# A change to a kernel

A Trainium2 kernel in raw Bass. Each change is traced through the code before it is run; then its result is given, and at the end why.

## The inputs

From the reference program:

~~~python
D_MODEL = 1024
BATCH = 1
SEQ = 512
DEPTH = 2
GRID_W = 64
NA_HEADS = 8
NA_HEAD_DIM = 64
NA_WIN_ROWS = 8
NA_WIN_COLS = 16
MLA_HEADS = 8
MLA_Q_RANK = 256
MLA_KV_RANK = 128
MLA_NOPE_DIM = 64
MLA_ROPE_DIM = 32
MLA_V_DIM = 64
ROPE_THETA = 10000.0
D_FF = 4 * D_MODEL
Q_BLOCK = 128
NORM_EPS = 1e-6
NA_WIDTH = NA_HEADS * NA_HEAD_DIM
MLA_WIDTH = MLA_HEADS * MLA_V_DIM
IN_SIZES = (NA_WIDTH, NA_WIDTH, NA_WIDTH, MLA_Q_RANK, MLA_KV_RANK, MLA_ROPE_DIM, 2 * D_MODEL)
IN_COLS = sum(IN_SIZES)
RPB_ROWS = 2 * NA_WIN_ROWS - 1
RPB_COLS = 2 * NA_WIN_COLS - 1
DEPTH_2 = 1
HEAD_DIM = 64
MIX_WIDTH = D_MODEL
GROUP_WIDTH = MIX_WIDTH // 4
CONV_WIDTH = 3
POOL_WINDOWS = (2, 4, 8, 16)
POOL_GROUP = GROUP_WIDTH // len(POOL_WINDOWS)
DSA_HEADS = GROUP_WIDTH // HEAD_DIM
IDX_HEADS = 8
IDX_DIM = 64
DSA_TOPK_MAX = 256
MOBA_HEADS = GROUP_WIDTH // HEAD_DIM
MOBA_BLOCK = 256
MOBA_TOPB_MAX = 3
REL_BUCKETS = 32
REL_MAX_DIST = 128
N_ATTN_HEADS = DSA_HEADS + MOBA_HEADS
def setup_inputs(seed=0):
    out = dict(first_inputs(seed))
    for name, value in second_inputs(seed + 1).items():
        if name != "x":
            out[name + "_2"] = value
    return out
def setup_inputs(seed=0):
    import zlib
    import numpy as np
    out = dict(_drawn_inputs(seed))
    spreads = {}
    factors = {'b_gate': 8.0,
     'rpb': 7.759,
     'g_q': 8.0,
     'g_kv': 3.471,
     'pool_scale_2': 3.005,
     'g_ple_2': 23.337}
    for name, (base, spread) in spreads.items():
        noise = np.random.default_rng([zlib.crc32(name.encode()), seed]).standard_normal(out[name].shape)
        drawn = base * np.exp(spread * noise) if base else spread * noise
        out[name] = __import__('jax').numpy.asarray(drawn.astype(out[name].dtype))
    for name, factor in factors.items():
        out[name] = (out[name] * factor).astype(out[name].dtype)
    return out
~~~

## The kernel

This version passes the check below. Parts that the changes do not touch are left out, as marked.

~~~python
from collections import Counter
from contextlib import ExitStack, contextmanager
import numpy as np
import concourse.bass as bass
from concourse import mybir
F32 = mybir.dt.float32
F32R = mybir.dt.float32r
I32 = mybir.dt.int32
ALU = mybir.AluOpType
ACT = mybir.ActivationFunctionType
AX = mybir.AxisListType
P = 128
D = 1024
S = 512
KT = D // P
TT = S // P
DEPTH = 2
CH = 2048
NEG = -1.0e30
TAKEN = -3.0e38
EPS = 1e-6
ROWS, COLS = 8, 64
NAH = MLAH = 8
HD = 64
C_Q, C_K, C_V, C_CQ, C_CKV, C_UQ, C_UKV = 0, 2, 4, 6, 7, 8, 9
C_GNA, C_BNA, C_GMLA, C_BMLA, C_OUT, C_FF = 10, 14, 16, 20, 22, 26
FFJ = 4
C_LAYER = C_FF + 8 * FFJ
C2_Z, C2_VI, C2_OUT, C2_GU, C2_DOWN, C2_PG, C2_PP, C2_END = 0, 10, 13, 17, 39, 55, 59, 60
H2T = 22
N_CHUNK = DEPTH * C_LAYER + C2_END
ADA_PRO = 4
ADA_LAY = 4
V_GMIX, V_GMLP, V_BG, V_GQ, V_GKV, NV1 = 0, 8, 16, 32, 34, 35
W_GF, W_PRE, W_PS, W_CW, W_MPOST, W_FPRE, W_FPOST, W_PLE, NV2 = 0, 8, 16, 18, 24, 32, 40, 48, 56
M_SHA, M_SCA, M_GA, M_SHM, M_SCM, M_GM = (NV1 + 8 * i for i in range(6))
class View:
    def __init__(self, eng, made, per, entered):
        self.eng, self.made, self.per, self.entered = eng, made, per, entered
        self.n = Counter()
        self.p = Counter()
        self.l = None
        self.j = None
        self.last = False
    def value(self, name, n):
        prologue, layer, ff = self.per.get(name, (0, 0, 0))
        if self.l is not None:
            n = self.l * (layer + FFJ * ff) + (prologue + n)
        if self.j is not None:
            n = n + self.j * ff
        return n
    def next(self, name, k=1, unit=1):
        self.n[name] += k * unit
        return self.value(name, self.n[name])
    def count(self, name, k):
        return self.value(name, self.n[name] + k)
    def skip(self, name, k=1):
        self.n[name] += k
    def own(self, name):
        return self.value(name, self.p[name])
    def tick(self, name, unit=1):
        frame = 0 if self.l is None else 3 if self.last else 2 if self.j is not None else 1
        self.made[name][frame] += unit
        self.p[name] += unit
        return unit
    @contextmanager
    def layers(self):
        self.n, self.p = Counter(), Counter()
        with self.eng.Fori(0, DEPTH) as l:
            self.l = l
            yield
        self.n, self.p = Counter(), Counter()
        self.l = DEPTH
        self.last = True
    @contextmanager
    def ff(self):
        n0, p0 = Counter(self.n), Counter(self.p)
        self.eng.sem_inc(self.entered)
        with self.eng.Fori(0, FFJ) as j:
            self.j = j
            yield
        self.j = None
        self.n, self.p = n0, p0
        for name, (_, _, ff) in self.per.items():
            self.n[name] += FFJ * ff
            self.p[name] += FFJ * ff
SIGNALS = """
ada2_seen ada2_scaled x_in consts_in pos_in c_sig ang_ready sin_done vec_ready lin_full lin_out sq_ready sq_used
std_ready scaled_ready hi_ready act_ready x_ready vodd_in bias_in s_full max_ready exp_done
p_ready pt_full pt_copied pv_done o_copied permuted rope_done osplit_hi osplit_ready merged_ready
square_ready small2_in rel_ready rel_out wide_in ix_full ix_relu ix_used ya_ready pool_d o_hi
prod_ready p_in dve_chain fin_out sum_step ada2_used acc_ready vec2_ready half_used bias_step
""".split()
def build(nc, per, a, out):
    made = {n: [0, 0, 0, 0] for n in SIGNALS}
    with ExitStack() as ctx:
        def sem(name):
            return ctx.enter_context(nc.semaphore(name))
        x_in = sem("x_in")
        consts_in = sem("consts_in")
        pos_in = sem("pos_in")
        c_sig = sem("c_sig")
        ang_ready = sem("ang_ready")
        sin_done = sem("sin_done")
        vec_ready = sem("vec_ready")
        lin_full = sem("lin_full")
        lin_out = sem("lin_out")
        sq_ready = sem("sq_ready")
        sq_used = sem("sq_used")
# ... lines 110 to 142 left out
        dve_chain = sem("dve_chain")
        fin_out = sem("fin_out")
        sems = dict(osplit_ready=osplit_ready, act_ready=act_ready, o_copied=o_copied)
        raw_landed = [sem(f"raw_landed{k}") for k in range(2)]
        ada_landed = [sem(f"ada_landed{k}") for k in range(KT)]
        ada2_landed = [sem(f"ada2_landed{k}") for k in range(2)]
        ada_used = sem("ada_used")
        ada_sum = sem("ada_sum")
        ada_full = sem("ada_full")
        ada_taken = sem("ada_taken")
        cact_ready = sem("cact_ready")
        sum_step = sem("sum_step")
        ada2_scaled = sem("ada2_scaled")
        ada2_seen = sem("ada2_seen")
        ada2_used = sem("ada2_used")
        acc_ready = sem("acc_ready")
        vec2_ready = sem("vec2_ready")
        bias_step = sem("bias_step")
        half_used = sem("half_used")
        w_hi = sem("w_hi")
        w_split = sem("w_split")
        mlp_entered = sem("mlp_entered")
        top = [nc.sbuf_base + (-nc.sbuf_base) % 64]
        def fixed(name, shape, dt=F32):
            t = nc.alloc_sbuf_tensor_at(name, [P] + shape, dt, offset=top[0])
            top[0] += (4 * int(np.prod(shape)) + 31) // 32 * 32
            return t
# ... lines 170 to 172 left out
        raw = fixed("raw", [2, CH])
        whi = fixed("whi", [2, CH], F32R)
        wlo = fixed("wlo", [2, CH], F32R)
# ... lines 176 to 191 left out
        cact = fixed("cact", [KT])
        modraw = fixed("modraw", [32])
# ... lines 194 to 201 left out
        def at(name, kb, shape, dt=F32):
            off = arena0 + int(kb * 1024)
            assert off + 4 * int(np.prod(shape)) <= arena_end, (name, kb, arena0, arena_end)
            return nc.alloc_sbuf_tensor_at(name, [P] + shape, dt, offset=off)
        ada = at("ada", 0, [KT, D])
        acc = at("acc", 62, [2, D])
# ... lines 208 to 214 left out
        o_na = at("o_na", 0, [4, S])
        o_mla = at("o_mla", 8, [4, S])
        QT = at("QT", 16, [4, S])
# ... lines 218 to 222 left out
        p_sb = at("p_sb", 64, [4, S])
        pt_sb = at("pt_sb", 72, [2, S])
        s_sb = at("s_sb", 76, [2, S])
        ada2 = at("ada2", 80, [2, D])
        acc_na = at("acc_na", 8, [D])
        acc_mla = at("acc_mla", 56, [D])
# ... lines 229 to 273 left out
        ps = ctx.enter_context(nc.psum_tensor("ps", [P, 8, 512], F32))
        B_S, B_T, B_O, B_N = 2, 4, 6, 7
        relscr = nc.dram_tensor("relscr", (8, 640), F32).ap()
        def backward(t, o, n):
            a0 = t[:]
            return bass.AP(tensor=a0.tensor, offset=a0.offset + o, ap=[list(a0.ap[0]), [-1, n]])
        na_units, mla_units, b2_units = [], [], []
# ... lines 281 to 307 left out
        def rpb_rows(l, h):
            o = a["rpb_rev"][bass.ds(l, 1), h]
            return bass.AP(tensor=o.tensor, offset=o.offset + 33, ap=[[1, 16], [48, 8], [1, 384]])
        def rel_wide(h):
            return bass.AP(tensor=relscr.tensor, offset=640 * h, ap=[[1, P], [1, S]])
        block = ctx.enter_context(nc.Block())
        @block.sync
        def _(sp):
            v = View(sp, made, per, mlp_entered)
            xv = a["x"].rearrange("o (r c) d -> (o c) r d", r=ROWS)
            for t in range(TT):
                sp.dma_start(xin[:, t, :], xv[16 * t:16 * t + 16]).then_inc(x_in, v.tick("x_in", 16))
            for dst, src in ((ident, "ident"), (ones, "ones"), (namask, "namask"), (vec1, "vec1"),
                             (vec2, "vec2"), (modf, "bada"), (cT, "cT"), (invf, "invf")):
                sp.dma_start(dst if dst is modf else dst[:], a[src]).then_inc(consts_in, v.tick("consts_in", 16))
            sp.dma_start(posi[:], a["positions"].broadcast_to((P, S))).then_inc(pos_in, v.tick("pos_in", 16))
            for k in range(KT):
                sp.dma_start(ada[:, k, :], a["w_ada"][k]).then_inc(ada_landed[k], 16)
            for k in range(2):
                sp.dma_start(raw[:, k, :], a["w_stream"][k]).then_inc(raw_landed[k], 16)
            with sp.Fori(1, ADA_PRO) as i:
                for k in range(KT):
                    sp.wait_ge(ada_used, KT * i + (k + 1 - KT))
                    sp.dma_start(ada[:, k, :], a["w_ada"][bass.ds(KT * i + k, 1)]
                                 .rearrange("o p f -> (o p) f")).then_inc(ada_landed[k], 16)
            with sp.Fori(1, N_CHUNK // 2) as i:
                for k in range(2):
                    sp.wait_ge(w_split, 2 * i + (k - 1))
                    sp.dma_start(raw[:, k, :], a["w_stream"][bass.ds(2 * i + k, 1)]
                                 .rearrange("o p f -> (o p) f")).then_inc(raw_landed[k], 16)
        @block.gpsimd
        def _(pool):
            v = View(pool, made, per, mlp_entered)
            def split_lo(c, n):
                pool.wait_ge(w_hi, n + 1)
                nc.gpsimd.tensor_tensor(wlo[:, c % 2, :], raw[:, c % 2, :],
                                        whi[:, c % 2, :].bitcast(F32),
                                        ALU.subtract).then_inc(w_split, 1)
            def split_pairs(pairs, first):
                with pool.Fori(0, pairs) as i:
                    for k in range(2):
                        split_lo(k, 2 * i + (first + k))
            def modulation(acc, first):
                for h in range(KT * first, KT * (first + 2)):
                    k = h % KT
                    pool.wait_ge(ada2_landed[h % 2], v.l * (8 * KT * ADA_LAY) + 16 * (h // 2 + 1))
                    pool.sem_inc(ada2_seen, v.tick("ada2_seen"))
                    if k == 0:
                        if h > KT * first:
                            pool.wait_ge(lin_full, v.next("lin_full"))
                            pool.sem_inc(ada2_seen, v.tick("ada2_seen"))
                        ins = nc.gpsimd.tensor_scalar(acc[:], ada2[:, h % 2, :], cact[:, k:k + 1],
                                                      None, ALU.mult)
                    else:
                        nc.gpsimd.tensor_scalar(ada2[:, h % 2, :], ada2[:, h % 2, :],
                                                cact[:, k:k + 1], None,
                                                ALU.mult).then_inc(ada2_scaled, v.tick("ada2_scaled"))
                        pool.wait_ge(ada2_scaled, v.own("ada2_scaled"))
                        ins = nc.gpsimd.tensor_tensor(acc[:], ada2[:, h % 2, :], acc[:], ALU.add)
                    ins.then_inc(ada2_used, v.tick("ada2_used"))
                    pool.wait_ge(ada2_used, v.own("ada2_used"))
                    if k == KT - 1:
                        pool.sem_inc(acc_ready, v.tick("acc_ready"))
            before, between = C_CQ + 2, C_UKV + 3
            with v.layers():
                for c in range(before):
                    split_lo(c, v.l * C_LAYER + c)
                v.skip("lin_full", 16)
                modulation(acc_na, 0)
                for c in range(before, between):
                    split_lo(c, v.l * C_LAYER + c)
                v.skip("lin_full", 1 + 4 + 8 + 8)
                modulation(acc_mla, 2)
                for c in range(between, C_LAYER):
                    split_lo(c, v.l * C_LAYER + c)
            split_pairs(C2_END // 2, DEPTH * C_LAYER)
        @block.scalar
        def _(act):
            v = View(act, made, per, mlp_entered)
            sc = nc.scalar
            def split_hi(c):
                k = c % 2
                if v.l is None:
                    n = 16 * (c // 2 + 1)
                else:
                    if v.last and c >= C2_END:
                        return
                    n = v.l * (8 * C_LAYER) + 16 * (c // 2 + 1)
                    if v.j is not None:
                        n = n + v.j * 64
                act.wait_ge(raw_landed[k], n)
                sc.activation(whi[:, k, :], raw[:, k, :], ACT.Copy).then_inc(w_hi, 1)
            def evac(i, dst, func=ACT.Copy, rows=slice(0, P), cols=S, **kw):
                act.wait_ge(lin_full, v.next("lin_full"))
                sc.activation(dst, ps[rows, i % 2, 0:cols], func, **kw).then_inc(lin_out, v.tick("lin_out"))
                act.wait_ge(lin_out, v.own("lin_out"))
                v.skip("lin_out")
            def square(t, src):
                if t >= 2:
                    act.wait_ge(sum_step, v.next("sum_step"))
                sc.activation(sq[:, t % 2, :], src, ACT.Square).then_inc(sq_ready, v.tick("sq_ready"))
                if t == KT - 1:
                    act.wait_ge(sum_step, v.next("sum_step", 2))
            def norm(n_tiles, dim, src=None, hi=None, shift=None):
                for t in range(n_tiles if src else 0):
                    if t >= 2:
                        act.wait_ge(sq_used, v.next("sq_used"))
                    sc.activation(sq[:, t % 2, :], src(t), ACT.Square).then_inc(sq_ready, v.tick("sq_ready"))
                act.wait_ge(sq_used, v.next("sq_used", min(2, n_tiles) if src else 1))
                sc.activation(std[:], ps[:, B_N, :], ACT.Sqrt, bias=eps[:, 0:1],
                              scale=1.0 / dim).then_inc(std_ready, v.tick("std_ready"))
# ... lines 419 to 426 left out
            def load_ada(h):
                act.dma_start(ada2[:, h % 2, :],
                              a["w_ada"][bass.ds(v.l * (KT * ADA_LAY) + (KT * ADA_PRO + h), 1)]
                              .rearrange("o p f -> (o p) f")).then_inc(ada2_landed[h % 2], 16)
            def attend(units, p, pt, sb, n=0, ada0=None):
                for i in range(len(units) + 4):
                    if i < len(units):
                        w = units[i]["n"]
                        biased = units[i]["bias"] is not None
                        act.wait_ge(max_ready, v.count("max_ready", i + 1))
                        src = sb[:, i % 2, 0:w] if biased else ps[:, B_S + i % 2, 0:w]
                        sc.activation(p[:, i % 4, 0:w], src, ACT.Exp, bias=nmax[:, i % 4, :],
                                      scale=-1.0 if biased else 1.0,
                                      accum_out=rsum[:, i % 4, :]).then_inc(exp_done, v.tick("exp_done"))
                    u = i - 3
                    if 0 <= u < len(units):
                        w = units[u]["n"]
                        act.wait_ge(pt_full, v.count("pt_full", u + 1))
                        if u >= 2:
                            act.wait_ge(pv_done, v.count("pv_done", u - 1))
                        sc.activation(pt[:, u % 2, 0:w], ps[:, B_T + u % 2, 0:w],
                                      ACT.Copy).then_inc(pt_copied, v.tick("pt_copied"))
                    u = i - 4
                    if units is b2_units and u >= 0 and u % 8 == 7:
                        act.wait_ge(pv_done, v.count("pv_done", u + 1))
                        sc.activation(act_hi[:, (6, 7, 4, 5)[u // 8], :], ps[:, B_O, :],
                                      ACT.Copy).then_inc(o_hi, v.tick("o_hi"))
                    if ada0 is not None and i % 2 and i < len(units):
                        h = ada0 + i // 2
                        act.wait_ge(ada2_used, v.next("ada2_used"))
                        if h + 2 < KT * ADA_LAY:
                            load_ada(h + 2)
                    if ada0 is not None and i in (20, len(units) + 3):
                        w = (ada0 // KT) + (i > 20)
                        evac(n + (i > 20), modraw[:, 8 * w:8 * w + 8], cols=8)
                act.wait_ge(pt_copied, v.own("pt_copied"))
                v.skip("max_ready", len(units))
                v.skip("pt_full", len(units))
                v.skip("pv_done", len(units))
                act.wait_ge(o_copied, v.next("o_copied", len(units) // 8))
            act.wait_ge(consts_in, v.next("consts_in", 8, 16))
            sc.activation(csig[:], cT[:], ACT.Sigmoid).then_inc(c_sig, v.tick("c_sig"))
            act.wait_ge(c_sig, v.own("c_sig"))
            act.wait_ge(ang_ready, v.next("ang_ready"))
            sc.activation(sinT[:], ang[:, 0, :], ACT.Sin)
            sc.activation(cosT[:], ang[:, 1, :], ACT.Sin).then_inc(sin_done, v.tick("sin_done"))
            act.wait_ge(sin_done, v.own("sin_done"))
            for t in range(KT):
                evac(t, x[:, t, :])
                square(t, x[:, t, :])
            for c in range(2):
                split_hi(c)
            with v.layers():
                act.wait_ge(vec_ready, v.next("vec_ready"))
                for h in range(NAH):
                    act.dma_start(relt[:, h, :], rpb_rows(v.l, h)).then_inc(bias_in, v.tick("bias_in", 16))
# ... lines 483 to 513 left out
                for t in range(4):
                    act.wait_ge(lin_full, v.next("lin_full"))
                    b = ps[:, n % 2, :]
                    sc.activation(qT[0:64, 2 * t, :], b[0:64, :], ACT.Copy, scale=96 ** -0.5)
# ... lines 518 to 527 left out
                for t in range(4):
                    act.wait_ge(lin_full, v.next("lin_full"))
                    b = ps[:, n % 2, :]
                    sc.activation(kT[0:64, 2 * t, :], b[0:64, :], ACT.Copy)
# ... lines 532 to 542 left out
                for br in range(2):
                    for t in range(4):
                        sc.activation(os_hi[:, t, :], (o_na, o_mla)[br][:, t, :], ACT.Copy).then_inc(osplit_hi, v.tick("osplit_hi"))
                        act.wait_ge(osplit_hi, v.own("osplit_hi"))
                    for c in range(4):
# ... lines 548 to 565 left out
                def residual(n, c0, gate):
                    for t in range(KT + 1):
                        if t < KT:
                            evac(n + t, ybuf[:, t % 2, :], scale=cur[:, gate + t:gate + t + 1])
                            if t % 2:
                                split_hi(c0 + t // 2 + 2)
                        if t:
                            act.wait_ge(x_ready, v.next("x_ready"))
                            square(t - 1, x[:, t - 1, :])
# ... lines 575 to 607 left out
            act.wait_ge(rel_ready, v.next("rel_ready"))
            act.wait_ge(lin_full, v.next("lin_full"))
            sc.activation(relrow[0:8, P - 1:P - 1 + S], ps[0:8, 0, :], ACT.Copy).then_inc(lin_out, v.tick("lin_out"))
            act.wait_ge(lin_out, v.own("lin_out"))
# ... lines 612 to 655 left out
            def added():
                for t in range(KT):
                    act.wait_ge(x_ready, v.next("x_ready"))
                    square(t, x[:, t, :])
                norm(KT, D, hi=lambda t: act_hi[:, t, :])
# ... lines 661 to 668 left out
            for c in range(H2T):
                act.wait_ge(lin_full, v.next("lin_full"))
                sc.activation(std[:], ps[:, n % 2, :], ACT.Sigmoid)
                sc.activation(sq[:, 0, :], ps[:, n % 2, :], ACT.Copy).then_inc(lin_out, v.tick("lin_out"))
# ... lines 673 to 680 left out
            for t in range(KT):
                act.wait_ge(half_used, v.next("half_used"))
                split_hi(C2_DOWN + 2 * t + 2)
                act.wait_ge(lin_full, v.next("lin_full"))
                sc.activation(fraw[:, t, :], ps[:, n % 2, :], ACT.Copy).then_inc(lin_out, v.tick("lin_out"))
                act.wait_ge(lin_out, v.own("lin_out"))
# ... lines 687 to 717 left out
        def _(dve):
            v = View(dve, made, per, mlp_entered)
            ve = nc.vector
            def chain(ins):
                ins.then_inc(dve_chain, v.tick("dve_chain"))
                dve.wait_ge(dve_chain, v.own("dve_chain"))
            def low(dst, src, hi, done):
                ve.tensor_tensor(dst, src, hi.bitcast(F32), ALU.subtract).then_inc(sems[done], v.tick(done))
                dve.wait_ge(sems[done], v.own(done))
            def norm(n_tiles, src, scale, hi, lo, shift=None):
# ... lines 728 to 744 left out
            def add_square(t):
                dve.wait_ge(sq_ready, v.next("sq_ready"))
                if t == 0:
                    ins = ve.tensor_copy(ssum[:], sq[:, 0, :])
                else:
                    ins = ve.tensor_tensor(ssum[:], ssum[:], sq[:, t % 2, :], ALU.add)
                ins.then_inc(sum_step, v.tick("sum_step"))
                dve.wait_ge(sum_step, v.own("sum_step"))
            def norm_add(src, w0):
                dve.wait_ge(std_ready, v.next("std_ready"))
                chain(ve.reciprocal(rstd[:], std[:]))
                for t in range(KT):
# ... lines 757 to 759 left out
                    ve.tensor_tensor(x[:, t, :], x[:, t, :], tmp[:, t % 2, :],
                                     ALU.add).then_inc(x_ready, v.tick("x_ready"))
                    dve.wait_ge(x_ready, v.own("x_ready"))
                    if t:
                        add_square(t - 1)
                add_square(KT - 1)
            def topk_round(m):
                t = m // 16 + 1
                s0, n = (0, 256, 640)[t - 1], P * (t + 1)
                sc = selm[:, s0:s0 + n]
                if m % 16 == 0:
                    chain(ve.tensor_tensor(sc[:, n - P:n], sc[:, n - P:n], caus[:], ALU.add))
                chain(ve.max(top8[:], sc))
                chain(ve.match_replace(sc, top8[:], sc, TAKEN))
                if m % 16 == 15:
                    chain(ve.tensor_scalar(sc, sc, TAKEN, NEG, ALU.not_equal, ALU.mult))
            def bias_tables(h):
                a0 = relt[:]
                for k in range(3):
                    o = 16 - 8 * k
                    ins = ve.tensor_tensor(
                        comb[:, h % 2, k, :].rearrange("p (j i) -> p j i", i=ROWS),
                        bass.AP(tensor=a0.tensor, offset=a0.offset + 384 * h + 383 - o,
                                ap=[list(a0.ap[0]), [-1, 32], [-48, 8]]), namask[:, k, :].rearrange("p (j i) -> p j i", i=ROWS),
                        ALU.add)
                chain(ins)
            def attend(units, p, sb, obuf):
                for i in range(len(units) + 4):
                    if i < len(units):
                        u = units[i]
                        n = u["n"]
                        if units is na_units and i % TT == 0:
                            bias_tables(u["head"])
                        dve.wait_ge(s_full, v.count("s_full", i + 1))
                        src = ps[:, B_S + i % 2, 0:n]
                        if u["sel"] is not None:
                            chain(ve.tensor_tensor(sb[:, i % 2, 0:n], src, u["sel"], ALU.add))
                            src = sb[:, i % 2, 0:n]
                        if u["bias"] is not None:
                            dve.sem_inc(bias_step, v.tick("bias_step"))
                            ins = ve.tensor_tensor_reduce(
                                out=sb[:, i % 2, 0:n], in0=src, in1=u["bias"], scale=-1.0,
                                scalar=-TAKEN, op0=ALU.add, op1=ALU.min, accum_out=nmax[:, i % 4, :])
                        else:
                            ins = ve.tensor_reduce(nmax[:, i % 4, :], src, AX.X, ALU.max, negate=True)
                        ins.then_inc(max_ready, v.tick("max_ready"))
                    w = i - 2
                    if 0 <= w < len(units):
                        n = units[w]["n"]
                        dve.wait_ge(exp_done, v.count("exp_done", w + 1))
                        chain(ve.reciprocal(rinv[:, w % 4, :], rsum[:, w % 4, :]))
                        ve.tensor_scalar(p[:, w % 4, 0:n], p[:, w % 4, 0:n], rinv[:, w % 4, :], None,
                                         ALU.mult).then_inc(p_ready, v.tick("p_ready"))
                    w = i - 4
                    if w >= 0 and w % 8 == 7:
                        dve.wait_ge(pv_done, v.count("pv_done", w + 1))
                        if units is b2_units:
                            dve.wait_ge(o_hi, v.next("o_hi"))
                            t = (6, 7, 4, 5)[w // 8]
                            low(act_lo[:, t, :], ps[:, B_O, :], act_hi[:, t, :], "o_copied")
                        else:
                            ve.tensor_copy(obuf[:, w // 8, :], ps[:, B_O, :]).then_inc(
                                o_copied, v.tick("o_copied"))
                    if units is b2_units and i < 16:
                        for m in range(3 * i, 3 * i + 3):
                            topk_round(m)
                dve.wait_ge(o_copied, v.own("o_copied"))
                v.skip("s_full", len(units))
                v.skip("exp_done", len(units))
                v.skip("pv_done", len(units))
            ve.memset(eps[:], EPS)
            dve.wait_ge(c_sig, v.next("c_sig"))
            ve.tensor_tensor(cact[:], cT[:], csig[:], ALU.mult).then_inc(cact_ready, 1)
            dve.wait_ge(cact_ready, 1)
            dve.wait_ge(pos_in, v.next("pos_in", 1, 16))
            dve.wait_ge(consts_in, v.next("consts_in", 8, 16))
            chain(ve.tensor_copy(kk[:, 0, :].rearrange("p (c r) -> p c r", r=ROWS),
                                 posi[:].rearrange("p (r c) -> p c r", r=ROWS)))
# ... lines 838 to 850 left out
            chain(ve.tensor_scalar(ang[:], ang[:], -3.1415925, 3.1415925, ALU.max, ALU.min))
            ve.tensor_scalar(ang[:, 0, :], ang[:, 0, :], invf[:, 1:2], None, ALU.mult).then_inc(ang_ready, v.tick("ang_ready"))
            dve.wait_ge(ang_ready, v.own("ang_ready"))
            for t in range(KT):
                add_square(t)
            with dve.Fori(0, ADA_PRO // 2) as i:
# ... lines 857 to 870 left out
                ve.tensor_tensor(modf[:, bass.ds(16 * i, 16)], ps[:, B_N, 0:16],
                                 modf[:, bass.ds(16 * i, 16)], ALU.add).then_inc(ada_taken, 1)
            dve.wait_ge(ada_taken, ADA_PRO // 2)
            with v.layers():
                ve.tensor_copy(cur[:, 0:NV1], vec1[:, bass.ds(v.l, 1), :].rearrange("p o m -> p (o m)"))
                chain(ve.tensor_copy(cur[:, NV1:NV1 + 16],
                                     mod[:, bass.ds(v.l, 1), 0:16].rearrange("p o m -> p (o m)")))
                ins = ve.scalar_tensor_tensor(scl[:, 0, :], cur[:, M_SCA:M_SCA + 8], 1.0,
                                              cur[:, V_GMIX:V_GMIX + 8], ALU.add, ALU.mult)
                ins.then_inc(vec_ready, v.tick("vec_ready"))
                dve.wait_ge(vec_ready, v.own("vec_ready"))
                dve.wait_ge(vec_ready, v.next("vec_ready"))
                norm(KT, lambda t: x[:, t, :], lambda t: scl[:, 0, t:t + 1],
                     lambda t: act_hi[:, t, :], lambda t: act_lo[:, t, :],
                     lambda t: cur[:, M_SHA + t:M_SHA + t + 1])
                dve.wait_ge(bias_in, v.next("bias_in", NAH, 16))
                v.skip("lin_out", 16)
                attend(na_units, p_sb, s_sb, o_na)
                v.skip("lin_out", 2)
                dve.wait_ge(lin_out, v.next("lin_out", 4))
                ve.tensor_tensor(rmul[0:32, 0, :], rraw[0:32, 2, :], cosT[0:32, :], ALU.mult)
                chain(ve.tensor_tensor(rmul[0:32, 1, :], rraw[32:64, 2, :], sinT[32:64, :], ALU.mult))
                for h in range(MLAH):
                    ins = ve.tensor_tensor(kT[64:96, h, :], rmul[0:32, 0, :], rmul[0:32, 1, :], ALU.add)
                ins.then_inc(rope_done, v.tick("rope_done"))
                dve.wait_ge(rope_done, v.own("rope_done"))
                for t0, k, c in ((0, 2, V_GQ), (2, 1, V_GKV)):
                    norm(k, lambda t: craw[:, t0 + t, :], lambda t: cur[:, c + t:c + t + 1],
                         lambda t: cn_hi[:, t0 + t, :], lambda t: cn_lo[:, t0 + t, :])
                v.skip("sq_ready", 3)
                dve.wait_ge(lin_out, v.next("lin_out", 8))
                for w in range(2):
                    ve.tensor_tensor(rmul[:, 0, :], rraw[:, w, :], cosT[:], ALU.mult)
                    chain(ve.tensor_tensor(rmul[:, 1, :], rraw[:, 2 + w, :], sinT[:], ALU.mult))
                    for h in range(4):
                        r = slice(32 * h, 32 * h + 32)
                        ins = ve.tensor_tensor(qT[64:96, 4 * w + h, :], rmul[r, 0, :], rmul[r, 1, :],
                                               ALU.add)
                    if w == 0:
                        chain(ins)
                ins.then_inc(rope_done, v.tick("rope_done"))
                dve.wait_ge(rope_done, v.own("rope_done"))
                v.skip("lin_out", 8)
                attend(mla_units, p_sb, s_sb, o_mla)
                dve.wait_ge(lin_out, v.next("lin_out", 2))
                chain(ve.tensor_tensor(modf[:, bass.ds(32 * v.l + 32, 32)], modraw[:],
                                       modf[:, bass.ds(32 * v.l + 32, 32)], ALU.add))
                chain(ve.tensor_copy(cur[:, NV1 + 16:NV1 + 48],
                                     mod[:, bass.ds(v.l, 1), 16:48].rearrange("p o m -> p (o m)")))
                ve.scalar_tensor_tensor(scl[:, 1, :], cur[:, M_SCM:M_SCM + 8], 1.0,
                                        cur[:, V_GMLP:V_GMLP + 8], ALU.add,
                                        ALU.mult).then_inc(vec2_ready, v.tick("vec2_ready"))
                dve.wait_ge(vec2_ready, v.own("vec2_ready"))
                for br in range(2):
                    o = (o_na, o_mla)[br]
                    dve.wait_ge(lin_out, v.count("lin_out", 0))
                    for t in range(4):
                        dve.wait_ge(osplit_hi, v.next("osplit_hi"))
                        low(os_lo[:, t, :], o[:, t, :], os_hi[:, t, :], "osplit_ready")
                    v.skip("lin_out", 8)
                    for t in range(KT):
                        dve.wait_ge(lin_out, v.next("lin_out"))
# ... lines 933 to 945 left out
                def residual():
                    for t in range(KT + 1):
                        if t < KT:
                            dve.wait_ge(lin_out, v.next("lin_out"))
                            ve.tensor_tensor(x[:, t, :], x[:, t, :], ybuf[:, t % 2, :],
                                             ALU.add).then_inc(x_ready, v.tick("x_ready"))
                            dve.wait_ge(x_ready, v.own("x_ready"))
                        if t:
                            add_square(t - 1)
# ... lines 955 to 1060 left out
            for t in range(KT):
                dve.wait_ge(lin_out, v.next("lin_out"))
                chain(ve.tensor_tensor(pg[:, t, :], pg[:, t, :], ybuf[:, t % 2, :], ALU.mult))
                ve.tensor_tensor(x[:, t, :], x[:, t, :], pg[:, t, :], ALU.add).then_inc(x_ready, v.tick("x_ready"))
                dve.wait_ge(x_ready, v.own("x_ready"))
        @block.tensor
        def _(pe):
            v = View(pe, made, per, mlp_entered)
            te = nc.tensor
            def bank(n):
                if v.n["lin_out"] >= 1:
                    pe.wait_ge(lin_out, v.count("lin_out", -1))
                v.skip("lin_out")
                return ps[:, n % 2, :]
            def chunk(c):
                n = v.l * C_LAYER + (c + 1)
                if v.j is not None:
                    n = n + v.j * 8
                pe.wait_ge(w_split, n)
                return whi[:, c % 2, :], wlo[:, c % 2, :]
            def three(out, w, a, start, stop, swap=False):
                (wh, wl), (ah, al) = w, a
                if swap:
                    (wh, wl), (ah, al) = a, w
                te.matmul(out, wh, ah, start=start, stop=False)
                te.matmul(out, wh, al, start=False, stop=False)
                return te.matmul(out, wl, ah, start=False, stop=stop)
            def linear(n, c, tiles, kts, cols, src, wait=None, each=None):
                wh, wl = chunk(c)
                def part(b, i, k):
                    o = k * cols + P * i
                    return three(b, (wh[:, o:o + P], wl[:, o:o + P]), src(k), k == 0, k == kts - 1)
                if wait is not None and tiles == 2:
                    b = [bank(n), bank(n + 1)]
                    for k in range(kts):
                        pe.wait_ge(sems[wait], v.next(wait))
                        for i in range(2):
                            ins = part(b[i], i, k)
                            if k == kts - 1:
                                ins.then_inc(lin_full, v.tick("lin_full"))
                    return n + tiles
                for i in range(tiles):
                    b = bank(n + i)
                    for k in range(kts):
                        if i == 0 and wait is not None:
                            pe.wait_ge(sems[wait], v.next(wait))
                        ins = part(b, i, k)
                    ins.then_inc(lin_full, v.tick("lin_full"))
                return n + tiles
            def by_token(n, c, kts, cols, src, width):
                wh, wl = chunk(c)
                for t in range(TT):
                    b = bank(n + t)
                    for k in range(kts):
                        o = k * cols + (cols - width)
                        ah, al = src(k)
                        ins = three(b[:, 0:width], (wh[:, o:o + width], wl[:, o:o + width]),
                                    (ah[:, P * t:P * t + P], al[:, P * t:P * t + P]),
                                    k == 0, k == kts - 1, swap=True)
                    ins.then_inc(lin_full, v.tick("lin_full"))
                return n + TT
            def norm(n_tiles):
                for t in range(n_tiles):
                    pe.wait_ge(sq_ready, v.next("sq_ready"))
                    te.matmul(ps[:, B_N, :], ones[:], sq[:, t % 2, :], start=(t == 0),
                              stop=(t == n_tiles - 1)).then_inc(sq_used, v.tick("sq_used"))
            def norm_x(steps=KT):
                pe.wait_ge(sum_step, v.next("sum_step", steps))
                v.skip("sq_ready", steps)
                te.matmul(ps[:, B_N, :], ones[:], ssum[:], start=True,
                          stop=True).then_inc(sq_used, v.tick("sq_used"))
            def attend(units, p, pt, n=0, acc=None):
                for i in range(len(units) + 4):
                    if i < len(units):
                        u = units[i]
                        if i >= 2:
                            pe.wait_ge(exp_done, v.count("exp_done", i - 1))
                        te.matmul(ps[:, B_S + i % 2, 0:u["n"]], u["q"], u["k"], start=True,
                                  stop=True).then_inc(s_full, v.tick("s_full"))
                    if acc is not None and i in (19, len(units) + 2):
                        w = i > 19
                        b = bank(n + w)
                        pe.wait_ge(acc_ready, v.next("acc_ready"))
                        for k in range(KT):
                            ins = te.matmul(b[:, k:k + 1], acc[:, P * k:P * k + P], ones[:, 0:1],
                                            start=True, stop=True)
                        ins.then_inc(lin_full, v.tick("lin_full"))
                    w = i - 3
                    if 0 <= w < len(units):
                        pe.wait_ge(p_ready, v.count("p_ready", w + 1))
                        if w >= 2:
                            pe.wait_ge(pt_copied, v.count("pt_copied", w - 1))
                        for b_ in range(units[w]["n"] // P):
                            ins = te.transpose(ps[:, B_T + w % 2, P * b_:P * b_ + P],
                                               p[:, w % 4, P * b_:P * b_ + P], ident[:])
                        ins.then_inc(pt_full, v.tick("pt_full"))
                    w = i - 4
                    if w >= 0:
                        u = units[w]
                        if w % 8 == 0 and w:
                            pe.wait_ge(o_copied, v.count("o_copied", w // 8))
                        pe.wait_ge(pt_copied, v.count("pt_copied", w + 1))
                        r = 64 * (u["head"] % 2)
                        o = ps[r:r + 64, B_O, P * u["t"]:P * u["t"] + P]
                        nb = u["n"] // P
                        for b_ in range(nb):
                            ins = te.matmul(o, u["v"][b_], pt[:, w % 2, P * b_:P * b_ + P],
                                            start=(b_ == 0), stop=(b_ == nb - 1))
                        ins.then_inc(pv_done, v.tick("pv_done"))
                for name in ("exp_done", "p_ready", "pt_copied"):
                    v.skip(name, len(units))
                pe.wait_ge(o_copied, v.next("o_copied", len(units) // 8))
            pe.wait_ge(consts_in, v.next("consts_in", 8, 16))
            pe.wait_ge(x_in, v.next("x_in", TT, 16))
            for t in range(KT):
                b = bank(t)
                for k in range(TT):
                    ins = te.transpose(b[:, P * k:P * k + P], xin[:, k, P * t:P * t + P], ident[:])
                ins.then_inc(lin_full, v.tick("lin_full"))
            with pe.Fori(0, ADA_PRO // 2) as i:
                for m in range(2):
# ... lines 1182 to 1233 left out
            v.skip("lin_out")
            te.matmul(ps[0:8, 0, :], relT[0:32, :], onehot[0:32, 0:S], start=True, stop=True).then_inc(lin_full, v.tick("lin_full"))
            norm_x()
            n = 1
# ... lines 1238 to 1242 left out
            for t in range(TT):
                for k in range(KT):
                    o = 256 * k + P
                    ins = three(b[:, 8 * t:8 * t + 8], (wh[:, o:o + 8], wl[:, o:o + 8]),
                                (act_hi[:, k, P * t:P * t + P], act_lo[:, k, P * t:P * t + P]),
                                k == 0, k == KT - 1, swap=True)
            ins.then_inc(lin_full, v.tick("lin_full"))
            n += 1
            for c in (1, 2):
                n = by_token(n, C2_VI + c, KT, 256, h, 256)
            pe.wait_ge(pool_d, v.next("pool_d", 2))
            for t in range(2):
                b = bank(n)
                te.matmul(b, poolw[:, t, :], zc[:, 6 + t, :], start=True, stop=True).then_inc(lin_full, v.tick("lin_full"))
                n += 1
            pe.wait_ge(lin_out, v.count("lin_out", 0))
# ... lines 1259 to 1274 left out
            for t in range(KT):
                b = bank(n)
                for half in range(2):
# ... lines 1278 to 1284 left out
                    if half == 0:
                        ins.then_inc(half_used, v.tick("half_used"))
                ins.then_inc(lin_full, v.tick("lin_full"))
                n += 1
            norm_x()
            norm_x()
            pe.wait_ge(p_in, v.next("p_in", 1, 16))
            for t in range(2):
                b = bank(n)
                for k in range(TT):
                    ins = te.transpose(b[:, P * k:P * k + P], pin[:, k, P * t:P * t + P], ident[:])
                ins.then_inc(lin_full, v.tick("lin_full"))
                n += 1
            for c in range(4):
# ... lines 1299 to 1302 left out
            for t in range(TT):
                for k in range(2):
                    b = bank(n)
                    for f in range(4):
                        ins = te.transpose(b[:, P * f:P * f + P], x[:, 4 * k + f, P * t:P * t + P],
                                           ident[:])
                    ins.then_inc(lin_full, v.tick("lin_full"))
                    n += 1
    return made
def host_constants():
# ... lines 1313 to 1337 left out
    return dict(ident=ident, ones=ones, namask=namask.reshape(P, 3, 256), invf=invf, onehot=onehot,
                pcnt=pcnt, caus=caus)
def chunks(w, cols):
    k, n = w.shape
    c = w.reshape(k // P, P, n // cols, cols).transpose(2, 1, 0, 3).reshape(n // cols, P, -1)
    return np.pad(c, ((0, 0), (0, 0), (0, CH - c.shape[2])))
def columns(v):
    return v.reshape(-1, P).T
def kernel(**inputs):
# ... lines 1347 to 1402 left out
    for final in (False, True):
        nc = bacc.Bacc("TRN2", target_bir_lowering=False, num_devices=1)
        aps = {k: nc.dram_tensor("in_" + k, v.shape, mybir.dt.from_np(v.dtype), kind="ExternalInput").ap()
               for k, v in arrays.items()}
        out = nc.dram_tensor("out", (1, S, D), F32, kind="ExternalOutput").ap()
        made = build(nc, counts, aps, out)
# ... lines 1409 to 1411 left out
def chunks_down(w):
    c = w.reshape(2, 11, P, KT, P).transpose(3, 0, 2, 1, 4).reshape(2 * KT, P, 11 * P)
    return np.pad(c, ((0, 0), (0, 0), (0, CH - 11 * P)))
~~~

## The check

Each version is built for the chip and then run in the instruction-level simulator with its race detector on. The run must end, and the outputs must be finite and agree with the reference within bounds. A version can fail by a data race, a semaphore race, a deadlock, NaN or inf, wrong values, a read of memory that it has not written, or a refusal by the build. The simulator fills memory that was never written with NaN and refuses most reads of bytes that still belong to an earlier tile.

## Change 1, to the kernel above

~~~diff
--- before.py
+++ after.py
@@ -85,7 +85,7 @@
             self.n[name] += FFJ * ff
             self.p[name] += FFJ * ff
 SIGNALS = """
-ada2_seen ada2_scaled x_in consts_in pos_in c_sig ang_ready sin_done vec_ready lin_full lin_out sq_ready sq_used
+x_in consts_in pos_in c_sig ang_ready sin_done vec_ready lin_full lin_out sq_ready sq_used
 std_ready scaled_ready hi_ready act_ready x_ready vodd_in bias_in s_full max_ready exp_done
 p_ready pt_full pt_copied pv_done o_copied permuted rope_done osplit_hi osplit_ready merged_ready
 square_ready small2_in rel_ready rel_out wide_in ix_full ix_relu ix_used ya_ready pool_d o_hi
@@ -152,8 +152,6 @@
         ada_taken = sem("ada_taken")
         cact_ready = sem("cact_ready")
         sum_step = sem("sum_step")
-        ada2_scaled = sem("ada2_scaled")
-        ada2_seen = sem("ada2_seen")
         ada2_used = sem("ada2_used")
         acc_ready = sem("acc_ready")
         vec2_ready = sem("vec2_ready")
@@ -337,50 +335,11 @@
                                  .rearrange("o p f -> (o p) f")).then_inc(raw_landed[k], 16)
         @block.gpsimd
         def _(pool):
-            v = View(pool, made, per, mlp_entered)
-            def split_lo(c, n):
-                pool.wait_ge(w_hi, n + 1)
-                nc.gpsimd.tensor_tensor(wlo[:, c % 2, :], raw[:, c % 2, :],
-                                        whi[:, c % 2, :].bitcast(F32),
-                                        ALU.subtract).then_inc(w_split, 1)
-            def split_pairs(pairs, first):
-                with pool.Fori(0, pairs) as i:
-                    for k in range(2):
-                        split_lo(k, 2 * i + (first + k))
-            def modulation(acc, first):
-                for h in range(KT * first, KT * (first + 2)):
-                    k = h % KT
-                    pool.wait_ge(ada2_landed[h % 2], v.l * (8 * KT * ADA_LAY) + 16 * (h // 2 + 1))
-                    pool.sem_inc(ada2_seen, v.tick("ada2_seen"))
-                    if k == 0:
-                        if h > KT * first:
-                            pool.wait_ge(lin_full, v.next("lin_full"))
-                            pool.sem_inc(ada2_seen, v.tick("ada2_seen"))
-                        ins = nc.gpsimd.tensor_scalar(acc[:], ada2[:, h % 2, :], cact[:, k:k + 1],
-                                                      None, ALU.mult)
-                    else:
-                        nc.gpsimd.tensor_scalar(ada2[:, h % 2, :], ada2[:, h % 2, :],
-                                                cact[:, k:k + 1], None,
-                                                ALU.mult).then_inc(ada2_scaled, v.tick("ada2_scaled"))
-                        pool.wait_ge(ada2_scaled, v.own("ada2_scaled"))
-                        ins = nc.gpsimd.tensor_tensor(acc[:], ada2[:, h % 2, :], acc[:], ALU.add)
-                    ins.then_inc(ada2_used, v.tick("ada2_used"))
-                    pool.wait_ge(ada2_used, v.own("ada2_used"))
-                    if k == KT - 1:
-                        pool.sem_inc(acc_ready, v.tick("acc_ready"))
-            before, between = C_CQ + 2, C_UKV + 3
-            with v.layers():
-                for c in range(before):
-                    split_lo(c, v.l * C_LAYER + c)
-                v.skip("lin_full", 16)
-                modulation(acc_na, 0)
-                for c in range(before, between):
-                    split_lo(c, v.l * C_LAYER + c)
-                v.skip("lin_full", 1 + 4 + 8 + 8)
-                modulation(acc_mla, 2)
-                for c in range(between, C_LAYER):
-                    split_lo(c, v.l * C_LAYER + c)
-            split_pairs(C2_END // 2, DEPTH * C_LAYER)
+            with pool.Fori(0, N_CHUNK // 2) as i:
+                for k in range(2):
+                    pool.wait_ge(w_hi, 2 * i + (k + 1))
+                    nc.gpsimd.tensor_tensor(wlo[:, k, :], raw[:, k, :], whi[:, k, :].bitcast(F32),
+                                            ALU.subtract).then_inc(w_split, 1)
         @block.scalar
         def _(act):
             v = View(act, made, per, mlp_entered)
@@ -456,9 +415,9 @@
                         act.wait_ge(ada2_used, v.next("ada2_used"))
                         if h + 2 < KT * ADA_LAY:
                             load_ada(h + 2)
-                    if ada0 is not None and i in (20, len(units) + 3):
-                        w = (ada0 // KT) + (i > 20)
-                        evac(n + (i > 20), modraw[:, 8 * w:8 * w + 8], cols=8)
+                    if ada0 is not None and i in (17, len(units) + 3):
+                        w = (ada0 // KT) + (i > 17)
+                        evac(n + (i > 17), modraw[:, 8 * w:8 * w + 8], cols=8)
                 act.wait_ge(pt_copied, v.own("pt_copied"))
                 v.skip("max_ready", len(units))
                 v.skip("pt_full", len(units))
@@ -783,7 +742,21 @@
                                 ap=[list(a0.ap[0]), [-1, 32], [-48, 8]]), namask[:, k, :].rearrange("p (j i) -> p j i", i=ROWS),
                         ALU.add)
                 chain(ins)
-            def attend(units, p, sb, obuf):
+            def modulation(summed, h):
+                k = h % KT
+                dve.wait_ge(ada2_landed[h % 2], v.l * (8 * KT * ADA_LAY) + 16 * (h // 2 + 1))
+                if k == 0:
+                    if h % (2 * KT):
+                        dve.wait_ge(lin_full, v.next("lin_full"))
+                    ins = ve.tensor_scalar(summed[:], ada2[:, h % 2, :], cact[:, 0:1], None, ALU.mult)
+                else:
+                    ins = ve.scalar_tensor_tensor(summed[:], ada2[:, h % 2, :], cact[:, k:k + 1],
+                                                  summed[:], ALU.mult, ALU.add)
+                ins.then_inc(ada2_used, v.tick("ada2_used"))
+                dve.wait_ge(ada2_used, v.own("ada2_used"))
+                if k == KT - 1:
+                    dve.sem_inc(acc_ready, v.tick("acc_ready"))
+            def attend(units, p, sb, obuf, summed=None, h0=0):
                 for i in range(len(units) + 4):
                     if i < len(units):
                         u = units[i]
@@ -803,6 +776,8 @@
                         else:
                             ins = ve.tensor_reduce(nmax[:, i % 4, :], src, AX.X, ALU.max, negate=True)
                         ins.then_inc(max_ready, v.tick("max_ready"))
+                    if summed is not None and i % 2 == 0 and i < len(units):
+                        modulation(summed, h0 + i // 2)
                     w = i - 2
                     if 0 <= w < len(units):
                         n = units[w]["n"]
@@ -885,7 +860,8 @@
                      lambda t: cur[:, M_SHA + t:M_SHA + t + 1])
                 dve.wait_ge(bias_in, v.next("bias_in", NAH, 16))
                 v.skip("lin_out", 16)
-                attend(na_units, p_sb, s_sb, o_na)
+                v.skip("lin_full", 16)
+                attend(na_units, p_sb, s_sb, o_na, acc_na, 0)
                 v.skip("lin_out", 2)
                 dve.wait_ge(lin_out, v.next("lin_out", 4))
                 ve.tensor_tensor(rmul[0:32, 0, :], rraw[0:32, 2, :], cosT[0:32, :], ALU.mult)
@@ -911,7 +887,8 @@
                 ins.then_inc(rope_done, v.tick("rope_done"))
                 dve.wait_ge(rope_done, v.own("rope_done"))
                 v.skip("lin_out", 8)
-                attend(mla_units, p_sb, s_sb, o_mla)
+                v.skip("lin_full", 1 + 4 + 8 + 8)
+                attend(mla_units, p_sb, s_sb, o_mla, acc_mla, 2 * KT)
                 dve.wait_ge(lin_out, v.next("lin_out", 2))
                 chain(ve.tensor_tensor(modf[:, bass.ds(32 * v.l + 32, 32)], modraw[:],
                                        modf[:, bass.ds(32 * v.l + 32, 32)], ALU.add))
@@ -1137,8 +1114,8 @@
                             pe.wait_ge(exp_done, v.count("exp_done", i - 1))
                         te.matmul(ps[:, B_S + i % 2, 0:u["n"]], u["q"], u["k"], start=True,
                                   stop=True).then_inc(s_full, v.tick("s_full"))
-                    if acc is not None and i in (19, len(units) + 2):
-                        w = i > 19
+                    if acc is not None and i in (15, len(units) + 2):
+                        w = i > 15
                         b = bank(n + w)
                         pe.wait_ge(acc_ready, v.next("acc_ready"))
                         for k in range(KT):
~~~

### Trace

1. Hunks in order.
 - SIGNALS and the semaphore list lose `ada2_seen` and `ada2_scaled`.
 - GpSimd: `View`, `split_lo`, `modulation` and the layered order give way to one loop over 88 pairs. It touches `w_hi`, `w_split`, `raw`, `whi`, `wlo`.
 - Scalar `attend`: the first `evac` into `modraw` moves from i=20 to i=17.
 - Vector: a new `modulation(summed, h)` touches `ada2`, `cact`, `acc_na`/`acc_mla`, `ada2_landed`, `lin_full`, `ada2_used`, `acc_ready`. It is called at even i.
 - Vector callers: skips of `lin_full` by 16 and 21, plus the new arguments.
 - Tensor `attend`: the first reduction moves from i=19 to i=15, in banks 0/1.

2. Removed semaphores. In the printed code only GpSimd ticked `ada2_seen`, with no wait on it, and only GpSimd waited on `ada2_scaled`. That wait guarded the scaled `ada2` tile between two GpSimd instructions. The new form has no intermediate, so the dependency goes with it.

3. GpSimd loop. `N_CHUNK` = 2*58+60 = 176, an even number, so 88 trips. First trip: waits `w_hi` 1 and 2 with slots 0 and 1. Trip 29: waits 59 and 60, chunks 58 and 59. The old layer 1 began at chunk 58, slot 0, waiting 59. Last: 175 and 176. The sequence is identical. Does faster splitting let SP overwrite `raw` early? SP waits `w_split` for `2 * i + (k - 1)`. For chunk 2 that is 1, met once chunk 0's subtraction completes, which itself follows `w_hi` 1. Both readers of slot 0 are finished. `wlo` is rewritten only after the matching `w_hi`, as before; the gate on PE's last use sits before `split_hi` on the Scalar side and does not change.

4. Operands on Vector. `scalar_tensor_tensor(summed, ada2, cact[:, k:k+1], summed, mult, add)` gives ada2*c + acc, the intended sum. All operands are fp32 in SBUF from partition 0, so both tensor inputs start in one quadrant, which the Trainium skill asks of a two-input Vector instruction. In-place output uses identical addresses. `cact` is written by Vector itself, with `wait_ge(cact_ready, 1)`. Each accumulation ends in `wait_ge(ada2_used, own)`, closing the read-after-write on `summed`. The skill says the pipeline drain alone would not make that safe; here a real completion wait exists.

5. Two consecutive waits before `tensor_scalar` at h=8: is that form accepted? The printed Vector code has `pv_done` then `o_hi` before `low`, so the same form is already built on that engine. The `bias_step` increment before `tensor_tensor_reduce` stays between its waits and that instruction, also when `ada2_used` precedes `s_full`.

6. `ada2` traffic. h=0 at i=0 waits `ada2_landed[0]` 16, and h=1 at i=2 waits slot 1 at 16. Scalar at i=1 waits `ada2_used` 1 and loads h=2 into slot 0; Vector reads it at i=4 after 32. Middle, h=7: i=14, slot 1, value 64. Last of the layer, h=31: slot 1, value 256, and layer 1 adds 8*8*4=256. A load into a slot is issued only after the Vector read completed, so neither the bytes nor the DMA increments overlap with an earlier wait. The initial two loads are in left-out lines and unchanged.

7. Counts of `lin_full` on Vector. Skip 16, then the h=8 wait is 17, the first NA reduction. Skipping 1+4+8+8 brings 38; the next value is 39.
 The removed GpSimd code made the same sequence: 16, 17, skip 21, next.

8. Check of step 7: 1+4+8+8 = 21, and 17+21 = 38, so the wait is 39. The 1 is the second NA reduction; the rest are the linears up to MLA. Scope: Vector's counter resets on entering and leaving `layers`, and the printed Vector code uses `lin_full` nowhere else. Left-out Vector lines could use it; the verdict does not rest on them.

9. Deadlock around the first reduction. `na_units` and `mla_units` carry 32 units (8 heads times 4 tiles). PE at i=15 needs `exp_done` 14, a free bank, and `acc_ready`, given by Vector at i=14 (h=7). Vector at i=14 needs `s_full` 15, issued by PE at i=14. PE at i=14 transposes w=11, needing `p_ready` 12 from Vector i=13. No cycle. Vector at i=16 needs `s_full` 17, so PE has passed i=15; that PE trip wanted `p_ready` 13, given at Vector i=14. PE at i=16 wants `exp_done` 15 and `p_ready` 14, the latter from Vector i=15. It then wants `pt_copied` 13 from Scalar i=15, which needs `max_ready` 16 and `ada2_used` 8, both already possible.

10. Scalar at i=17: `max_ready` 18 needs Vector past i=16, whose `lin_full` 17 came from PE i=15. Then it waits `ada2_used` 9, from Vector i=16, then evacuates. Had PE stayed at 19, Vector at i=16 would block; the shift to 15 avoids that. The index `w` is 0/1 for NA and 2/3 for MLA with `i > 17`.

11. Last reduction: h=15 on Vector at i=30 gives `acc_ready`; PE takes it at i=34, Scalar evacuates at i=35. Scalar at i=31 waits `ada2_used` 16, from i=30. Vector's `pv_done` 32 comes from PE i=35. All clear.

12. Aliasing. `acc_na` (8 to 12 KiB) lies under `o_mla` (8 to 16 KiB). Vector writes `o_mla` first in MLA at i=11. PE's last `acc_na` read is at NA i=34, and Vector waits `pv_done` for unit 31, after it, with matmuls completing in program order. `acc[:]` rewritten at h=8 waits for PE's `lin_full`. `acc_mla` at 56 KiB now starts no earlier than MLA attention; other tenants are in left-out lines, but its last read stays at PE i=34.

13. Semaphore races. `ada2_used` and `acc_ready` have one incrementing engine each. The third `acc_ready` increment per layer comes after PE passed its second wait, by the `pv_done` wait of step 12; the second comes after `lin_full` 17, which follows PE's first. No wait can be met by a foreign increment.

14. Weighing. No fault emerged. The riskiest access is Vector rewriting `acc_na`/`acc_mla` at h=8 and h=24 while PE may read it; `dve.wait_ge(lin_full, v.next("lin_full"))` closes it, and the move to i=15 keeps it free of a cycle. Residual doubt lies in left-out Vector lines and arena tenants. The forecast is a pass.

Verdict before the run: it passes the check (chance of passing: 88 in 100).

### Result

The version passed the check.

## Why change 1 passed

A near version deadlocked:

~~~text
DeadlockException: Deadlock detected!
simulate(): machine quiescent with 9 timeline(s) still parked — deadlock:
  Core 0: DVE waits for PE, PE waits for DVE.
  The program has branches, so an instruction said to be still to come may never run.
  Core 0: DVE is stuck at I-3865 (TensorScalarPtr, kernel.py:751): lin_full (Sem107) is 24 and must be >= 25. PE I-6758 (Matmult, kernel.py:1064) adds 1 on each pass of its loop, and PE is stuck in that loop at I-7330; 214 more instructions would add to it.
[cut]
~~~

From that version to this one:

~~~diff
--- before.py
+++ after.py
@@ -416,7 +416,7 @@
                         if h + 2 < KT * ADA_LAY:
                             load_ada(h + 2)
-                    if ada0 is not None and i in (20, len(units) + 3):
-                        w = (ada0 // KT) + (i > 20)
-                        evac(n + (i > 20), modraw[:, 8 * w:8 * w + 8], cols=8)
+                    if ada0 is not None and i in (17, len(units) + 3):
+                        w = (ada0 // KT) + (i > 17)
+                        evac(n + (i > 17), modraw[:, 8 * w:8 * w + 8], cols=8)
                 act.wait_ge(pt_copied, v.own("pt_copied"))
                 v.skip("max_ready", len(units))
@@ -1115,6 +1115,6 @@
                         te.matmul(ps[:, B_S + i % 2, 0:u["n"]], u["q"], u["k"], start=True,
                                   stop=True).then_inc(s_full, v.tick("s_full"))
-                    if acc is not None and i in (19, len(units) + 2):
-                        w = i > 19
+                    if acc is not None and i in (15, len(units) + 2):
+                        w = i > 15
                         b = bank(n + w)
                         pe.wait_ge(acc_ready, v.next("acc_ready"))
~~~

The easiest break is the circle between Vector and PE around the first reduction. Moving the sums to Vector puts `dve.wait_ge(lin_full, v.next("lin_full"))` for h=8 inside trip i=16, after that trip's `max_ready` but before its `p_ready` for unit 14, which is count 15. The wait asks for 8 prologue signals plus 17, so 25 in layer 0.

In the near version PE reduced at `i in (19, len(units) + 2)`. At i=17 its `pe.wait_ge(p_ready, v.count("p_ready", w + 1))` wants 15, which Vector posts only after its `lin_full` wait. PE therefore never reaches i=19. This fits the message: `lin_full` is 24 and must be >= 25, "DVE waits for PE, PE waits for DVE". The part of the message shown does not name PE's wait; by the code it is `p_ready` 15, the first wait on Vector that PE cannot pass.

`i in (15, len(units) + 2)` breaks the circle. `acc_ready` comes from Vector at i=14, and PE at i=14 needs only `p_ready` 12, posted at Vector i=13. PE can post the 25th signal without anything from Vector's later trips. The same `lin_full` wait keeps Vector from rewriting the accumulator while PE reads it. Scalar's evacuation at i=17 follows PE's reduction. The rule comes from the code's program order on each engine; chip behaviour was not run.

The trace in hindsight. The forecast was right. Steps 9 and 10 decided it, and "Had PE stayed at 19, Vector at i=16 would block" is what the near run shows.
Step 9 has a false detail: `pt_copied` 13 from Scalar i=15 "needs `max_ready` 16 and `ada2_used` 8". The wait for `ada2_used` 8 stands after that copy in the trip; the copy needs only 7, passed at i=13, and also `pt_full` 13, which the step omits.
The unit count of 32, the cause of the skip by 21, the initial `ada2` loads, the gate on `wlo` and the tenants near `acc_mla` rested on left-out lines. The pass settles, for the simulator, that no race or wrong value arises there, and that the doubled waits in step 5 build.

To carry over. When work with a cross-engine wait moves into another engine's software-pipelined loop, list which signals of the same trip stand after the wait and check that the partner can reach its answering instruction without them.
